# A change to a kernel

A Trainium2 kernel in Tile for eight cores. Each change is traced through the code before it is run; then its result is given, and at the end why.

## The inputs

From the reference program:

~~~python
D_MODEL = 1024
BATCH = 1
SEQ = 512
DEPTH = 1
ATTN_HEADS = 8
ATTN_KV_GROUPS = 2
HEAD_DIM = 64
IDX_HEADS = 4
IDX_DIM = 64
TOPK_MAX = 256
Q_BLOCK = 128
NUM_BUCKETS = 32
MAX_DISTANCE = 128
HGRN_HEADS = 4
HGRN_DIM = 128
HGRN_CHUNK = 64
CONV_W = 512
CONV_K = 3
D_FF = 4 * D_MODEL
ATTN_W = ATTN_HEADS * HEAD_DIM
KV_W = ATTN_KV_GROUPS * HEAD_DIM
HGRN_W = HGRN_HEADS * HGRN_DIM
N_BRANCH = 3
EPS = 1e-6
SPLITS = (ATTN_W, KV_W, KV_W,
          IDX_HEADS * IDX_DIM, IDX_DIM, IDX_HEADS,
          HGRN_W, HGRN_W, HGRN_W, HGRN_W,
          CONV_W, CONV_W, CONV_W,
          N_BRANCH * D_MODEL)
D_IN_PROJ = sum(SPLITS)
kernel_name = "hybrid_dsa_hgrn2_shortconv_block"
_drawn_inputs = setup_float32
def setup_float32(seed: int = 0) -> dict:
    key = jax.random.key(0)
    ks = jax.random.split(key, 16)
    f32 = jnp.float32
    def nrm(k, shape, scale):
        return jax.random.normal(k, shape, f32) * scale
    def gain(k, shape):
        return 1.0 + 0.02 * jax.random.normal(k, shape, f32)
    return {
        'x': nrm(ks[0], (BATCH, SEQ, D_MODEL), 1.0),
        'rel_bias': nrm(ks[1], (NUM_BUCKETS, ATTN_HEADS), 0.5),
        'hgrn_lb': nrm(ks[2], (DEPTH, HGRN_W), 1.0),
        'ln_mix_g': gain(ks[3], (DEPTH, D_MODEL)),
        'w_in': nrm(ks[4], (DEPTH, D_MODEL, D_IN_PROJ), D_MODEL ** -0.5),
        'q_norm_g': gain(ks[5], (DEPTH, HEAD_DIM)),
        'k_norm_g': gain(ks[6], (DEPTH, HEAD_DIM)),
        'hgrn_norm_g': gain(ks[7], (DEPTH, HGRN_DIM)),
        'conv_w': nrm(ks[8], (DEPTH, CONV_K, CONV_W), CONV_K ** -0.5),
        'w_up_attn': nrm(ks[9], (DEPTH, ATTN_W, D_MODEL), ATTN_W ** -0.5),
        'w_up_hgrn': nrm(ks[10], (DEPTH, HGRN_W, D_MODEL), HGRN_W ** -0.5),
        'w_up_conv': nrm(ks[11], (DEPTH, CONV_W, D_MODEL), CONV_W ** -0.5),
        'w_out': nrm(ks[12], (DEPTH, D_MODEL, D_MODEL), D_MODEL ** -0.5),
        'ln_mlp_g': gain(ks[13], (DEPTH, D_MODEL)),
        'w_mlp_up': nrm(ks[14], (DEPTH, D_MODEL, D_FF), D_MODEL ** -0.5),
        'w_mlp_down': nrm(ks[15], (DEPTH, D_FF, D_MODEL), D_FF ** -0.5),
    }
def setup_float32(seed=0):
    import zlib
    import numpy as np
    out = dict(_drawn_inputs(seed))
    spreads = {}
    factors = {'q_norm_g': 8.0, 'k_norm_g': 8.0, 'hgrn_norm_g': 8.0, 'ln_mlp_g': 3.287, 'rel_bias': 5.199}
    for name, (base, spread) in spreads.items():
        noise = np.random.default_rng([zlib.crc32(name.encode()), seed]).standard_normal(out[name].shape)
        drawn = base * np.exp(spread * noise) if base else spread * noise
        out[name] = __import__('jax').numpy.asarray(drawn.astype(out[name].dtype))
    for name, factor in factors.items():
        out[name] = (out[name] * factor).astype(out[name].dtype)
    return out
def setup_inputs():
    return {k: jnp.asarray(v).astype(jnp.bfloat16) for k, v in setup_float32(0).items()}
~~~

## The kernel

This version passes the check below.

~~~python
import math
import numpy as np
import ml_dtypes
import concourse.bass as bass
from concourse import mybir
BF = mybir.dt.bfloat16
F32 = mybir.dt.float32
AF = mybir.ActivationFunctionType
ALU = mybir.AluOpType
AX = mybir.AxisListType
TAGS = {'z1': 'zA', 'z3': 'zA', 'z2': 'zB', 'lk': 'zB', 'oh': 'o2', 'D': 't10', 'hf': 'cj', 'j2': 'cj',
        'ksq': 'g2a', 'qf': 'g2b', 'qsq': 'g2c', 'ikf': 'g2d', 'tm0': 'g2b', 'tm1': 'g2c', 'tm2': 'g2d',
        'kn': 't4a', 'yar': 't4a', 'XK': 't4b', 'aT': 't4b', 'E': 't5', 'wc': 't6a', 'wt': 't6b',
        'x2g': 'bvs', 'yhs': 'hg', 'jo': 'th', 'h2': 's0', 'h2T': 'gt', 'mix': 'wk', 'widx': 't5',  'part0': 'hf32', 'part1': 'g2a', 'part2': 'hf32', 'part3': 'g2a',
        'fr0': 't6a', 'fr1': 't6b', 'fr2': 't5', 'fr3': 'XQ', 'rc0': 'rl0', 'rc1': 'rl1', 'rc2': 'lf', 'rc3': 'o2',
        'wa': 't16', 'wo': 't16', 'MR': 't10', 'yr': 't8c', 'u': 'ccs1', 'hhi': 'pe0', 'hlo': 'pe1', 'hTl': 'pe2', 'kf': 'k2', 'x2': 'k2',
        'rr0': 'zA', 'rr1': 'zB', 'wh': 't8c', 'h2r': 't8c'}
EPS = 1e-6
NEG = -1e30
ALL8 = ("core_a", "core_b", "hbm")
GRP = [list(range(8))]
def input_shard_spec():
    return {
        "x": (None, ALL8, None),
        "w_up_attn": (None, None, ALL8),
        "w_up_hgrn": (None, None, ALL8),
        "w_up_conv": (None, None, ALL8),
        "w_mlp_up": (None, None, ALL8),
        "w_mlp_down": (None, ALL8, None),
        "conv_w": (None, None, ("core_a", "core_b")),
    }
def _bucket(d):
    d = np.maximum(d, 0)
    df = np.maximum(d, 1).astype(np.float32)
    large = 16 + (np.log(df / np.float32(16)) / np.float32(math.log(8.0)) * np.float32(16)).astype(np.int32)
    large = np.minimum(large, 31)
    return np.where(d < 16, d, large)
def _consts():
    bf = ml_dtypes.bfloat16
    c = {}
    c["ident"] = np.eye(128, dtype=bf)
    j = np.arange(1024)
    oh = np.zeros((33, 1024), dtype=np.float32)
    b = _bucket(511 - j)
    for jj in range(512):
        oh[b[jj], jj] = 1.0
    oh[32, 512:] = 1.0
    c["oh"] = oh.astype(bf)
    q = np.arange(64)
    s = np.arange(256)
    cm = np.zeros((8, 128, 256), dtype=np.float32)
    for r in range(8):
        for hf in range(2):
            t = 64 * r + q
            cm[r, hf * 64:(hf + 1) * 64] = np.where((hf * 256 + s)[None, :] <= t[:, None], 0.0, NEG)
    core = np.zeros((8, 128, 264), dtype=np.float32)
    core[:, :, 0:256] = cm
    core[0::2, :, 256] = NEG
    c["core"] = core.astype(bf)
    rep = np.zeros((128, 2, 128), dtype=np.float32)
    for hf in range(2):
        for i in range(2):
            rep[hf * 64 + q, hf, i * 64 + q] = -NEG
    rv = np.zeros((128, 128), dtype=np.float32)
    for i in range(2):
        rv[i * 64 + 63 - q, i * 64 + q] = 1.0
    m = np.zeros((128, 8, 128), dtype=np.float32)
    i = np.arange(128)
    for l in range(7):
        B = 128 >> l
        same = (i[:, None] // B) == (i[None, :] // B)
        m[:, l, :] = same & ((i[:, None] % B) < B // 2) & ((i[None, :] % B) >= B // 2)
    m[:, 7, :] = np.eye(128)
    pm = np.zeros((128, 2, 128), dtype=np.float32)
    for hf in range(2):
        for h2 in range(2):
            pm[hf * 64 + q, 0, h2 * 64 + q] = 1.0
    pm[q, 1, 64 + q] = 1.0
    pf = pm[:, 0, :].copy()
    sel = np.zeros((128, 4, 64), dtype=np.float32)
    for R in range(8):
        for t in range(4):
            for jj in range(16):
                sel[R * 16 + jj, t, 16 * t + jj] = 1.0
    c["cb"] = np.concatenate([pm.reshape(128, 256), rep.reshape(128, 256), rv, sel.reshape(128, 256), m.reshape(128, 1024)], axis=1).astype(bf)
    eye = np.eye(128, dtype=np.float32)
    c["cf"] = np.concatenate([pf, eye, eye[::-1], np.roll(eye, 64, axis=1)], axis=1)
    return c
def kernel(tc, ins, outs):
    nc = tc.nc
    pid = nc.partition_id()
    grp = pid // 2
    half = pid % 2
    C = {k: nc.inline_tensor(v, name="c_" + k) for k, v in _consts().items()}
    sb = tc.sbuf_pool(name="sb", bufs=1)
    pp = tc.psum_pool(name="pp", bufs=1)
    dr = tc.tile_pool(name="dr", bufs=1, space=bass.MemoryType.DRAM)
    V, A, P, T, S = nc.vector, nc.scalar, nc.gpsimd, nc.tensor, nc.sync
    RP = nc.gpsimd
    with sb as pool, pp as psum, dr as dpool, tc.manual_schedule():
        def t(shape, dt, name):
            return pool.tile(shape, dt, name=name, tag=TAGS.get(name, name))
        turn = list(range(8))
        def ps(shape=(128, 512), dt=F32, b=None):
            if b is None:
                b = turn.pop(0)
                turn.append(b)
            return psum.tile(list(shape), dt, name="ps", tag="bank%d" % b)
        def mm(out, lhsT, rhs, start=True, stop=True):
            T.matmul(out, lhsT=lhsT, rhs=rhs, start=start, stop=stop)
        def act(out, in_, func=AF.Copy, **kw):
            A.activation(out=out, in_=in_, func=func, **kw)
        def stt(out, in0, scalar, in1, op0, op1, eng=None):
            (eng or V).scalar_tensor_tensor(out=out, in0=in0, scalar=scalar, in1=in1, op0=op0, op1=op1)
        def tt(out, a, b, op, eng=None):
            (eng or V).tensor_tensor(out=out, in0=a, in1=b, op=op)
        def ts(out, a, s1, op0, eng=None, s2=None, op1=None):
            if op1 is None:
                (eng or V).tensor_scalar(out=out, in0=a, scalar1=s1, scalar2=None, op0=op0)
            else:
                (eng or V).tensor_scalar(out=out, in0=a, scalar1=s1, scalar2=s2, op0=op0, op1=op1)
        class Exchange:
            def __init__(self, stream, outs_):
                self.cm = tc.collective(replica_groups=GRP, shared_outs=outs_, sems=len(outs_), stream=stream)
                self.cc = self.cm.__enter__()
                self.free = list(self.cc.sems)
            def send(self, dst, src, **kw):
                recv = self.free.pop(0)
                inc = self.cc.remote_dma_broadcast_einops(dst, src, remote_sem=recv, **kw)
                self.cc.wait_inc(recv, inc, acquire=[dst])
            def close(self):
                self.cm.__exit__(None, None, None)
        W = ins["w_in"][0].rearrange("(a p) d -> p a d", p=128)
        X = ins["x"][0]
        ident = t([128, 128], BF, "ident")
        xc = t([128, 512], BF, "xc")
        g1 = t([128, 512], BF, "g1")
        g2 = t([128, 512], BF, "g2")
        cf = t([128, 4, 128], F32, "cf")
        pairf, identf, antif, swapf = (cf[:, n] for n in range(4))
        widx = t([128, 8, 324], BF, "widx")
        wa = t([128, 8, 768], BF, "wa")
        wh = t([128, 8, 4, 128], BF, "wh")
        rows = t([16, 128], BF, "rows")
        V.memset(rows[:], 0.0)
        negh = t([128, 16], F32, "negh")
        V.memset(negh[:], -0.5)
        tiny = t([128, 16], F32, "tiny")
        act(tiny[:], negh[:], AF.Square)
        for ch in range(2):
            S.dma_start(out=xc[ch * 64:(ch + 1) * 64, :], in_=X[:, ch * 512:(ch + 1) * 512])
        cfv = C["cf"][:].rearrange("p (a b) -> p a b", a=4)
        A.dma_start(out=cf[:, 0:1], in_=cfv[:, 0:1])
        for ch in range(2):
            A.dma_start(out=g1[ch * 64:(ch + 1) * 64, :], in_=ins["ln_mix_g"][0, ch * 512:(ch + 1) * 512].partition_broadcast(64))
        S.dma_start(out=ident[:], in_=C["ident"][:])
        S.dma_start(out=widx[:], in_=W[:, :, 768:1092])
        def load_wh(n):
            S.dma_start(out=wh[:, :, n, :], in_=W[:, :, bass.ds(grp * 128 + (1092 + 512 * n), 128)])
        load_wh(1)
        oh = t([33, 1024], BF, "oh")
        rbx = t([33, 8], BF, "rbx")
        core = t([128, 264], BF, "core")
        V.memset(rbx[32:33, :], NEG)
        S.dma_start(out=oh[:], in_=C["oh"][:])
        S.dma_start(out=rbx[0:32, :], in_=ins["rel_bias"][:, :])
        S.dma_start(out=core[:], in_=C["core"][bass.ds(pid, 1)].rearrange("a p f -> (a p) f"))
        cmask = core[:, 0:256]
        S.dma_start(out=rows[8:11, :], in_=ins["conv_w"][0])
        for n, nm in ((11, "q_norm_g"), (12, "k_norm_g")):
            S.dma_start(out=rows[n:n + 1, :].rearrange("a (b c) -> a b c", b=2), in_=ins[nm][:, :].unsqueeze(1).to_broadcast([1, 2, 64]))
        hrp = t([128, 9, 8, 64], BF, "hrp")
        P.memset(hrp[:, 0], 0.0)
        ika = t([128, 8, 2, 64], BF, "ika")
        kvr = t([128, 8, 4, 64], BF, "kvr")
        first = Exchange("in", [hrp[:, 1:9], ika[:], kvr[:]])
        onesf = t([128, 256], F32, "onesf")
        P.memset(onesf[:], 1.0)
        selm = t([128, 256], BF, "selm")
        qbd = t([128, 4, 128], BF, "qbd")
        P.memset(qbd[:], 0.0)
        def rpow(dst, src, n, parts=128, inv=1.0, eng=V):
            eng.tensor_scalar(out=dst, in0=src, scalar1=inv, scalar2=EPS, op0=ALU.mult, op1=ALU.add)
            tt(dst, dst, negh[0:parts, 0:n], ALU.pow, RP)
        def hx(k):
            return (k % 4) * 2 + k // 4
        ss1 = t([128, 1], F32, "ss1")
        r1 = t([128, 1], F32, "r1")
        j1 = t([128, 512], BF, "j2")
        act(j1[:], xc[:], AF.Square, accum_out=ss1[:])
        pss1 = ps((128, 1))
        mm(pss1[:], pairf, ss1[:])
        rpow(r1[:], pss1[:], 1, inv=1.0 / 1024)
        hf = t([128, 512], F32, "hf32")
        hhi = t([128, 512], BF, "hhi")
        hlo = t([128, 512], BF, "hlo")
        stt(hhi[:], xc[:], r1[:], g1[:], ALU.mult, ALU.mult)
        stt(hf[:], xc[:], r1[:], g1[:], ALU.mult, ALU.mult)
        tt(hlo[:], hf[:], hhi[:], ALU.subtract)
        hTo = t([128, 8, 64], BF, "hTo")
        hTl = t([128, 8, 64], BF, "hTl")
        for n, (src, dst) in enumerate(((hhi, hTo), (hlo, hTl))):
            p = ps((128, 4, 128), BF)
            for j in range(4):
                T.transpose(p[:, j], src[:, j * 128:(j + 1) * 128], ident[:])
            act(dst[:].rearrange("p (a b) c -> p a (b c)", b=2), p[:])
        first.send(hrp[:, 1:9], hTo[:], repeat="R p b f -> S p R b f")
        pik = ps((128, 64))
        for n in range(16):
            k, src = n // 2, (hTo, hTl)[n % 2]
            for i in range(2):
                mm(pik[i * 64:(i + 1) * 64, :], widx[:, k, 256:320], src[:, hx(k), :], n == 0, n == 15)
        ik2 = t([128, 2, 64], BF, "ik2")
        act(ik2[:, 0], pik[:])
        tt(ik2[:, 1], pik[:], ik2[:, 0], ALU.subtract)
        first.send(ika[:], ik2[:], repeat="R p b f -> S p R b f")
        hw = t([128, 5, 8, 64], BF, "hw")
        P.memset(wa[0:1, 0, 512:513], 0.0)
        piq = ps((128, 2, 64))
        for j in range(2):
            for n in range(16):
                k, src = n // 2, (hTo, hTl)[n % 2]
                mm(piq[:, j], widx[:, k, j * 128:(j + 1) * 128], src[:, hx(k), :], n == 0, n == 15)
        piw = ps((128, 4))
        for n in range(16):
            k, src = n // 2, (hTo, hTl)[n % 2]
            for i in range(2):
                mm(piw[i * 64:(i + 1) * 64, :], src[:, hx(k), :], widx[:, k, 320:324], n == 0, n == 15)
        iw = t([128, 4], F32, "iw")
        iqh = t([128, 2, 64], BF, "iqh")
        iql = t([128, 2, 64], BF, "iql")
        act(iqh[:], piq[:])
        tt(iql[:], piq[:], iqh[:], ALU.subtract)
        act(iw[:], piw[:])
        S.dma_start(out=wa[:, :, 512:768], in_=W[:, :, 512:768])
        S.dma_start(out=hw[:], in_=hrp[:, bass.ds(half * 4, 5)])
        S.dma_start(out=cf[:, 1:4], in_=cfv[:, 1:4])
        S.dma_start(out=wa[:, :, 0:512], in_=W[:, :, 0:512])
        load_wh(0)
        sc = [ps((128, 2, 256)) for _ in range(2)]
        terms = ((iqh, 0), (iql, 0), (iqh, 1))
        for j in range(2):
            for n, (qq, hl) in enumerate(terms):
                for hf_ in range(2):
                    for i in range(2):
                        r = slice(i * 64, (i + 1) * 64)
                        mm(sc[i][hf_ * 64:(hf_ + 1) * 64, j, :], qq[r, j, :], ika[r, hf_ * 4:(hf_ + 1) * 4, hl, :], n == 0, n == 2)
        rl = [t([128, 2, 256], F32, "rl%d" % i) for i in range(2)]
        s0 = t([128, 256], F32, "s0")
        s0b = t([128, 256], F32, "s0b")
        prev = cmask
        for n in range(4):
            j, i = n // 2, n % 2
            act(rl[i][:, j], sc[i][:, j], AF.Relu)
            dst = (s0, s0b)[n % 2]
            stt(dst[:], rl[i][:, j], iw[:, n:n + 1], prev, ALU.mult, ALU.add)
            prev = dst[:]
        top = t([128, 128], F32, "top")
        wk = t([128, 256], F32, "wk")
        def topk():
            cur = s0b
            for r in range(16):
                V.max(out=top[:, r * 8:(r + 1) * 8], in_=cur[:])
                yield
                if r < 15:
                    V.match_replace(out=wk[:], in_to_replace=top[:, r * 8:(r + 1) * 8], in_values=cur[:], imm_value=-3.0e38)
                    cur = wk
                    yield
        rounds = topk()
        def step(n=1):
            for _ in range(n):
                next(rounds, None)
        pz = ps((128, 2, 256))
        for k in range(8):
            mm(pz[:, 0], wh[:, k, 1], hrp[:, 1:5, hx(k), :], k == 0, k == 7)
        cols = t([128, 16], F32, "cols")
        pr2 = ps((128, 16), BF)
        T.transpose(pr2[:], rows[:], ident[0:16, 0:16])
        act(cols[:, 8:16], pr2[:, 8:16])
        gqk = t([128, 1], F32, "gqk")
        stt(gqk[:], cols[:, 11:12], 0.125, cols[:, 12:13], ALU.mult, ALU.mult)
        bvs = t([8, 1024], BF, "bvs")
        for c2 in range(2):
            pb = ps((8, 512))
            mm(pb[:], rbx[:], oh[:, c2 * 512:(c2 + 1) * 512])
            act(bvs[:, c2 * 512:(c2 + 1) * 512], pb[:])
        bvd = dpool.tile([8, 1024], BF, name="bvd")
        A.dma_start(out=bvd[:], in_=bvs[:])
        pkv = ps((128, 256))
        for k in range(8):
            for i in range(2):
                mm(pkv[i * 64:(i + 1) * 64, :], hTo[:, hx(k), :], wa[:, k, 512:768], k == 0, k == 7)
        kvo = t([128, 4, 64], BF, "kvo")
        kf = t([64, 2, 64], F32, "kf")
        kss = t([64, 2], F32, "kss")
        junk = t([64, 64], F32, "junk")
        for g in range(2):
            act(junk[:], pkv[0:64, g * 64:(g + 1) * 64], AF.Square, accum_out=kss[:, g:g + 1])
        act(kf[:].rearrange("p a b -> p (a b)"), pkv[0:64, 0:128])
        act(kvo[:, 2:4].rearrange("p a b -> p (a b)"), pkv[:, 128:256])
        rpow(kss[:], kss[:], 2, 64, inv=1.0 / 64, eng=P)
        kn = t([64, 2, 2, 64], F32, "kn")
        tt(kn[:], kf[:].unsqueeze(2).to_broadcast([64, 2, 2, 64]), kss[:].unsqueeze(2).unsqueeze(3).to_broadcast([64, 2, 2, 64]), ALU.mult, P)
        for k in range(8):
            mm(pz[:, 1], wh[:, k, 1], hw[:, 1:5, hx(k), :], k == 0, k == 7)
        pq = ps((64, 512))
        pqh = ps((128, 256))
        pk = ps((128, 2, 64))
        z1 = t([128, 512], F32, "z1")
        z2 = t([128, 512], F32, "z2")
        z3 = t([128, 512], F32, "z3")
        lf = t([128, 512], F32, "lf")
        tz = t([128, 512], F32, "tz")
        kk = t([128, 512], BF, "kk")
        pzf = pz[:].rearrange("p a b -> p (a b)")
        act(z1[:], pzf, AF.Abs)
        act(z2[:], z1[:], AF.Exp, scale=-1.0)
        for g in range(2):
            T.transpose(pk[:, g], kn[:, g].rearrange("p a b -> p (a b)"), identf[0:64, 0:64])
        act(kvo[:, 0:2], pk[:], scale=gqk[:])
        act(z3[:], z2[:], AF.Ln, bias=1.0)
        for k in range(8):
            mm(pq[:], hTo[:, hx(k), :], wa[:, k, 0:512], k == 0, k == 7)
        for k in range(8):
            mm(pqh[:], wh[:, k, 0], hw[:, 1:5, hx(k), :], k == 0, k == 7)
        step(11)
        stt(lf[:], pzf, 0.0, z3[:], ALU.min, ALU.subtract)
        step()
        G = t([128, 512], F32, "G")
        V.tensor_tensor_scan(out=G[:, 256:512], data0=onesf[:], data1=lf[:, 256:512], initial=0.0, op0=ALU.mult, op1=ALU.add)
        step()
        first.send(kvr[:], kvo[:], repeat="R p b f -> S p R b f")
        P.memset(wh[0:1, 0, 2, 0:1], 0.0)
        load_wh(2)
        load_wh(3)
        wc = t([128, 8, 3, 128], BF, "wc")
        for n in (1, 2, 0):
            S.dma_start(out=wc[:, :, n, :], in_=W[:, :, bass.ds(grp * 128 + (3140 + 512 * n), 128)])
        cb = t([128, 1920], BF, "cb")
        S.dma_start(out=cb[:], in_=C["cb"][:])
        pairm = cb[:, 0:256].rearrange("p (a b) -> p a b", a=2)
        rep = cb[:, 256:512].rearrange("p (a b) -> p a b", a=2)
        rev = cb[:, 512:640]
        sel = cb[:, 640:896].rearrange("p (a b) -> p a b", a=4)
        lmask = cb[:, 896:1920].rearrange("p (a b) -> p a b", a=8)
        bias = t([128, 4, 512], BF, "bias")
        for i in range(2):
            base = bvd[:, bass.ds(448 - pid * 64, 64)]
            src = bass.AP(base.tensor, base.offset + i * 1024, [[1, 64], [2048, 4], [1, 512]])
            S.dma_start(out=bias[i * 64:(i + 1) * 64], in_=src)
        wt = t([128, 8, 3, 128], BF, "wt")
        for n in (1, 2, 0):
            S.dma_start(out=wt[:, :, n, :], in_=W[:, :, bass.ds(pid * 128 + (4676 + 1024 * n), 128)])
        gh = t([128, 128], BF, "gh")
        S.dma_start(out=gh[:], in_=ins["hgrn_norm_g"][0].partition_broadcast(128))
        wu = t([128, 3, 4, 128], BF, "wu")
        for n, nm in ((1, "w_up_hgrn"), (2, "w_up_conv"), (0, "w_up_attn")):
            S.dma_start(out=wu[:, n], in_=ins[nm][0].rearrange("(a p) d -> p a d", p=128))
        for ch in range(2):
            S.dma_start(out=g2[ch * 64:(ch + 1) * 64, :], in_=ins["ln_mlp_g"][0, ch * 512:(ch + 1) * 512].partition_broadcast(64))
        first.close()
        ident2 = t([128, 128], BF, "ident2")
        P.tensor_scalar(out=ident2[:], in0=ident[:], scalar1=2.0, scalar2=None, op0=ALU.mult)
        qf = t([64, 512], F32, "qf")
        qss = t([64, 8], F32, "qss")
        for g in range(8):
            act(junk[:], pq[:, g * 64:(g + 1) * 64], AF.Square, accum_out=qss[:, g:g + 1])
        act(qf[:], pq[:])
        act(tz[:], pzf, AF.Tanh, scale=0.5)
        act(kk[:], tz[:], scale=-0.5, bias=0.5)
        qh = t([128, 256], BF, "qh")
        act(qh[:], pqh[:])
        D = t([128, 10, 256], F32, "D")
        E = t([128, 10, 256], BF, "E")
        XK = t([128, 8, 256], BF, "XK")
        XQ = t([128, 9, 256], BF, "XQ")
        Gw = G[:, 256:512]
        kkb = kk[:, 256:512].unsqueeze(1)
        qhb = qh[:].unsqueeze(1)
        def decay(l, eng):
            B = 256 >> l
            gv = Gw.rearrange("p (n b) -> p n b", b=B)
            dv = D[:, l].rearrange("p (n b) -> p n b", b=B)
            h = B // 2
            gm = gv[:, :, h - 1:h].to_broadcast([128, 256 // B, h])
            tt(dv[:, :, 0:h], gm, gv[:, :, 0:h], ALU.subtract, eng)
            if eng is V:
                step()
            tt(dv[:, :, h:B], gv[:, :, h:B], gm, ALU.subtract, eng)
            if eng is V:
                step()
        act(E[:, 8], Gw, AF.Exp)
        decay(4, P)
        decay(5, P)
        decay(6, V)
        decay(7, V)
        rpow(qss[:], qss[:], 8, 64, inv=1.0 / 64, eng=P)
        qn = t([64, 8, 64], BF, "qn")
        tt(qn[:], qf[:].rearrange("p (h d) -> p h d", h=8), qss[:].unsqueeze(2).to_broadcast([64, 8, 64]), ALU.mult, P)
        act(E[:, 4:8], D[:, 4:8], AF.Exp)
        pih = ps((128, 2, 128))
        for a in range(2):
            for k in range(8):
                for rr in range(2):
                    mm(pih[rr * 64:(rr + 1) * 64, a], hrp[:, 1 + 2 * a + rr, hx(k), :], wh[:, k, 2], k == 0, k == 7)
        ih = t([128, 2, 128], BF, "ih")
        iv = t([128, 2, 128], BF, "iv")
        act(ih[:], pih[:])
        piw2 = ps((128, 2, 256))
        for a in range(2):
            for k in range(8):
                for rr in range(2):
                    mm(piw2[rr * 64:(rr + 1) * 64, a], hw[:, 1 + 2 * a + rr, hx(k), :], wh[:, k, 2:4].rearrange("p a b -> p (a b)"), k == 0, k == 7)
        for l in (0, 1):
            decay(l, V)
        tt(XK[:, 4:8], E[:, 4:8], kkb.to_broadcast([128, 4, 256]), ALU.mult, P)
        V.tensor_tensor_scan(out=G[:, 0:256], data0=onesf[:], data1=lf[:, 0:256], initial=0.0, op0=ALU.mult, op1=ALU.add)
        step()
        for l in (2, 3):
            decay(l, V)
        act(E[:, 0:4], D[:, 0:4], AF.Exp)
        act(iv[:], piw2[:, :, 0:128])
        hg = t([128, 2, 128], F32, "hg")
        act(hg[:], piw2[:, :, 128:256])
        th = t([128, 2, 128], F32, "th")
        act(th[:], hg[:], AF.Tanh, scale=0.5)
        flagf = t([128, 1], F32, "flagf")
        P.tensor_copy(out=flagf[:], in_=core[:, 256:257])
        tt(D[:, 9], G[:, 255:256].to_broadcast([128, 256]), G[:, 0:256], ALU.subtract, P)
        kd = t([128, 256], BF, "kd")
        vb = t([128, 4, 128], BF, "vb")
        pcs = []
        for n in (1, 2):
            p = ps((128, 258))
            for k in range(8):
                mm(p[:, 0:2], wc[:, k, n], hw[:, 0, hx(k), 62:64], k == 0, k == 7)
            for k in range(8):
                mm(p[:, 2:258], wc[:, k, n], hw[:, 1:5, hx(k), :], k == 0, k == 7)
            c = t([128, 258], F32, "ccs%d" % n)
            act(c[:], p[:])
            pcs.append(c)
            if n == 1:
                act(E[:, 9], D[:, 9], AF.Exp, bias=flagf[:])
                tt(kd[:], kk[:, 0:256], E[:, 9], ALU.mult, P)
                for rr in range(2):
                    r = slice(rr * 64, (rr + 1) * 64)
                    act(vb[r], kvr[r, rr::2, 2:4, :].rearrange("p a b c -> p a (b c)"))
        pcb = ps((128, 256))
        for k in range(8):
            mm(pcb[:], wc[:, k, 0], hw[:, 1:5, hx(k), :], k == 0, k == 7)
        cbs = t([128, 256], F32, "cbs")
        act(cbs[:], pcb[:])
        ub = t([128, 258], BF, "ub")
        tt(ub[:], pcs[0][:], pcs[1][:], ALU.mult, P)
        wdg = t([128, 3, 128], BF, "wdg")
        for n in range(3):
            P.tensor_scalar(out=wdg[:, n], in0=ident[:], scalar1=cols[:, 8 + n:9 + n], scalar2=None, op0=ALU.mult)
        pqt = ps((128, 4, 64), BF)
        for j in range(4):
            T.transpose(pqt[:, j, :], qn[:, 2 * j:2 * j + 2, :].rearrange("p a b -> p (a b)"), ident[0:64, 0:64])
        act(qbd[0:64, :, 0:64], pqt[0:64])
        act(qbd[64:128, :, 64:128], pqt[64:128])
        sgg = t([128, 2, 128], F32, "sgg")
        sg = t([128, 2, 128], F32, "sg")
        tt(XQ[:, 4:9], E[:, 4:9], qhb.to_broadcast([128, 5, 256]), ALU.mult)
        step()
        tt(XK[:, 0:4], E[:, 0:4], kkb.to_broadcast([128, 4, 256]), ALU.mult)
        step()
        tt(XQ[:, 0:4], E[:, 0:4], qhb.to_broadcast([128, 4, 256]), ALU.mult)
        step()
        pLs = [ps(b=n) for n in range(4)]
        for j in range(4):
            mm(pLs[j][:], qbd[:, j], kvr[:, :, j // 2, :], True, False)
        MP = t([128, 2, 8, 128], BF, "MP")
        MR = t([128, 4, 4, 128], BF, "MR")
        hb = t([128, 2, 256], BF, "hb")
        lb = t([128, 128], BF, "lb")
        def levels(w, h4):
            c = slice(w * 128, (w + 1) * 128)
            p = ps((128, 4, 128), b=4 + w * 2 + h4)
            for l4 in range(4):
                l = h4 * 4 + l4
                if l < 7:
                    mm(p[:, l4], XK[:, l + 1, c], XQ[:, l + 1, c])
                else:
                    mm(p[:, l4], kk[:, 256 + w * 128:384 + w * 128], qh[:, c])
            act(MR[:, w * 2 + h4], p[:])
            tt(MP[:, w, h4 * 4:(h4 + 1) * 4], MR[:, w * 2 + h4], lmask[:, h4 * 4:(h4 + 1) * 4], ALU.mult, P)
        for h4 in (1, 0):
            for w in range(2):
                levels(w, h4)
        pst = ps((128, 2, 256), b=4)
        for a in range(2):
            mm(pst[:, a], kd[:, a * 128:(a + 1) * 128], XQ[:, 8, :])
        act(hb[:], pst[:])
        pst = ps((128, 384), b=5)
        mm(pst[:, 0:128], XK[:, 0, 0:128], XQ[:, 0, 128:256])
        act(lb[:], pst[:, 0:128])
        for n in range(3):
            mm(pst[:, 128:384], wdg[:, n], ub[:, n:n + 256], n == 0, n == 2)
        for j in range(4):
            mm(pLs[j][:], rev, bias[:, j], False, False)
        stt(sg[:], th[:], 1.0, hg[:], ALU.add, ALU.mult)
        step()
        stt(sgg[:], sg[:], 0.5, gh[:].unsqueeze(1).to_broadcast([128, 2, 128]), ALU.mult, ALU.mult)
        step(40)
        yhc = t([128, 2, 256], BF, "yhc")
        yr = t([128, 8, 2, 256], BF, "yr")
        yar = t([128, 8, 4, 64], BF, "yar")
        mixr = t([128, 8, 64], BF, "mixr")
        mid = Exchange("mid", [yr[:], yar[:], mixr[:]])
        tau = t([128, 3, 512], F32, "tau")
        pg = {}
        todo = [(b, k) for b in (1, 2, 0) for k in range(8)]
        gate_bank = {1: 7, 2: 4, 0: 7}
        def gates(n):
            for b, k in todo[:n]:
                if k == 0:
                    pg[b] = ps(b=gate_bank[b])
                mm(pg[b][:], wt[:, k, b], hrp[:, 1:9, hx(k), :], k == 0, k == 7)
                if k == 7:
                    act(tau[:, b], pg[b][:], AF.Tanh, scale=0.5)
            del todo[:n]
        pm = ps((128, 512), b=6)
        T.transpose(pm[:, 0:128], top[:], swapf)
        tsw = t([128, 128], F32, "tsw")
        V.tensor_copy(out=tsw[:], in_=pm[:, 0:128])
        T.transpose(pm[:, 128:256], tsw[:], antif)
        jk = t([128, 128], F32, "jk")
        thr = t([128, 1], F32, "thr")
        tt(jk[:], pm[:, 128:256], top[:], ALU.max)
        V.tensor_reduce(out=thr[:], in_=jk[:], axis=AX.X, op=ALU.min)
        gt = t([128, 256], BF, "ltb")
        eq = t([128, 256], BF, "eq")
        cnt = t([128, 2], F32, "cnt")
        V.tensor_scalar(out=eq[:], in0=s0b[:], scalar1=thr[:], scalar2=None, op0=ALU.is_equal, op1=ALU.add, accum_out=cnt[:, 1:2])
        V.tensor_scalar(out=gt[:], in0=s0b[:], scalar1=thr[:], scalar2=None, op0=ALU.is_gt, op1=ALU.add, accum_out=cnt[:, 0:1])
        cntb = t([128, 2], BF, "cntb")
        V.tensor_copy(out=cntb[:], in_=cnt[:])
        gates(4)
        mm(pm[:, 256:257], pairm[:, 0, :], cntb[:, 0:1], True, False)
        mm(pm[:, 256:257], pairm[:, 1, :], cntb[:, 1:2], False, True)
        tr = t([128, 256], BF, "tr")
        V.tensor_tensor_scan(out=tr[:], data0=onesf[:], data1=eq[:], initial=0.0, op0=ALU.mult, op1=ALU.add)
        nd = t([128, 1], F32, "nd")
        act(nd[:], pm[:, 256:257], scale=-1.0, bias=128.0)
        tt(yhc[:, 1], cbs[:], pst[:, 128:384], ALU.mult)
        se = t([128, 256], BF, "se")
        stt(se[:], tr[:], nd[:], eq[:], ALU.is_le, ALU.mult)
        stt(selm[:], gt[:], -1.0, se[:], ALU.add, ALU.add)
        oss = t([128, 2], F32, "oss")
        yh = t([128, 2, 128], BF, "yh")
        jo = t([128, 2, 128], F32, "jo")
        pov = ps((128, 2, 128), b=5)
        for w in range(2):
            lst = [(MP[:, w, l], iv[:, w]) for l in range(8)]
            lst += [(hb[:, a, w * 128:(w + 1) * 128], ih[:, a]) for a in range(2)]
            if w == 1:
                lst.append((lb[:], iv[:, 0]))
            for n, (l_, r_) in enumerate(lst):
                mm(pov[:, w], l_, r_, n == 0, n == len(lst) - 1)
        for w in range(2):
            act(jo[:, w], pov[:, w], AF.Square, accum_out=oss[:, w:w + 1])
        rpow(oss[:], oss[:], 2, inv=1.0 / 128, eng=P)
        yat = t([128, 4, 64], BF, "yat")
        dgs, pes, sms, pbs = {}, {}, {}, {}
        def smax(j):
            pL = pLs[j]
            mx = pool.tile([128, 1], F32, name="mx%d" % j)
            V.tensor_reduce(out=mx[:], in_=pL[:], axis=AX.X, op=ALU.max, negate=True)
            pes[j] = t([128, 512], BF, "pe%d" % j)
            sms[j] = pool.tile([128, 1], F32, name="sm%d" % j)
            act(pes[j][:], pL[:], AF.Exp, bias=mx[:], accum_out=sms[j][:])
        def norm(j):
            sm = sms[j]
            V.reciprocal(out=sm[:], in_=sm[:])
            dgs[j] = t([128, 128], BF, "dgs%d" % j)
            ts(dgs[j][:], ident[:], sm[:], ALU.mult)
        def probs(j):
            pT = ps((128, 4, 128), b=j)
            for c in range(4):
                mm(pT[:, c], pes[j][:, c * 128:(c + 1) * 128], dgs[j][:])
            pbs[j] = t([128, 4, 128], BF, "pb%d" % j)
            return pT
        def values(j):
            g = j // 2
            for c in range(4):
                for i in range(2):
                    mm(pyT[i * 64:(i + 1) * 64, j, :], vb[:, c, g * 64:(g + 1) * 64], pbs[j][:, c, i * 64:(i + 1) * 64], c == 0, c == 3)
        for j in range(4):
            for hf_ in range(2):
                mm(pLs[j][:, hf_ * 256:(hf_ + 1) * 256], rep[:, hf_], selm[:], False, hf_ == 1)
        smax(0)
        smax(1)
        for w in range(2):
            stt(yh[:, w], pov[:, w], oss[:, w:w + 1], sgg[:, w], ALU.mult, ALU.mult)
        smax(2)
        gates(4)
        pyt = ps((128, 256), BF, b=6)
        for w in range(2):
            T.transpose(pyt[:, w * 128:(w + 1) * 128], yh[:, w], ident[:])
        act(yhc[:, 0], pyt[:])
        mid.send(yr[:], yhc[:], repeat="R p b f -> S p R b f")
        wo = t([128, 8, 1024], BF, "wo")
        wov = ins["w_out"][0].rearrange("(a p) d -> p a d", p=128)
        P.memset(wo[0:1, 0, 0:1], 0.0)
        S.dma_start(out=wo[:, 0:4], in_=wov[:, 0:4])
        norm(0)
        p0 = probs(0)
        V.tensor_copy(out=pbs[0][:], in_=p0[:])
        smax(3)
        norm(1)
        p1 = probs(1)
        act(pbs[1][:], p1[:])
        pyT = ps((128, 4, 64), b=5)
        values(0)
        norm(2)
        p2 = probs(2)
        V.tensor_copy(out=pbs[2][:], in_=p2[:])
        values(1)
        norm(3)
        p3 = probs(3)
        act(pbs[3][:, 0:2], p3[:, 0:2])
        V.tensor_copy(out=pbs[3][:, 2:4], in_=p3[:, 2:4])
        values(2)
        values(3)
        act(yat[:], pyT[:])
        mid.send(yar[:], yat[:], repeat="R p b f -> S p R b f")
        wmu = t([128, 8, 512], BF, "wmu")
        P.memset(wo[0:1, 4, 0:1], 0.0)
        P.memset(wmu[0:1, 0, 0:1], 0.0)
        S.dma_start(out=wo[:, 4:8], in_=wov[:, 4:8])
        S.dma_start(out=wmu[:], in_=ins["w_mlp_up"][0].rearrange("(a p) d -> p a d", p=128))
        gates(24)
        tm = [t([128, 512], F32, "tm%d" % b) for b in range(3)]
        def warm(n):
            p = ps()
            for _ in range(n):
                mm(p[:], wmu[:, 0, 0:128], wmu[:, 1, :])
        for b in (1, 2):
            p = ps()
            for k in range(4):
                mm(p[:], wu[:, b, k], yr[:, 2 * k:2 * k + 2, b - 1, :], k == 0, k == 3)
            stt(tm[b][:], tau[:, b], 1.0, p[:], ALU.add, ALU.mult)
        tt(tm[1][:], tm[1][:], tm[2][:], ALU.add)
        p = ps()
        for k in range(4):
            mm(p[:], wu[:, 0, k], yar[:, :, k, :], k == 0, k == 3)
        stt(tm[0][:], tau[:, 0], 1.0, p[:], ALU.add, ALU.mult)
        mix = t([128, 512], BF, "mix")
        tt(mix[:], tm[0][:], tm[1][:], ALU.add)
        mid.send(mixr[:], mix[:], rearrange="R p (S t) -> S p R t")
        wmd = t([128, 4, 1024], BF, "wmd")
        P.memset(wmd[0:1, 0, 0:1], 0.0)
        S.dma_start(out=wmd[:], in_=ins["w_mlp_down"][0].rearrange("(a p) d -> p a d", p=128))
        mid.close()
        h2r = t([128, 2, 8, 4, 64], BF, "h2r")
        rcs = [t([128, 4, 256], BF, "rc%d" % c) for c in range(4)]
        frs = [t([64, 8, 256], BF, "fr%d" % c) for c in range(4)]
        fin = Exchange("fin", [h2r[:, 0], h2r[:, 1]] + [r[:] for r in rcs] + [f[:] for f in frs])
        px = ps()
        mm(px[:], ident2[:], xc[:], True, False)
        warm(8)
        for k in range(8):
            for ch in range(2):
                mm(px[ch * 64:(ch + 1) * 64, :], mixr[:, k, :], wo[:, k, ch * 512:(ch + 1) * 512], False, k == 7)
        x2 = t([128, 512], F32, "x2")
        x2g = t([128, 512], F32, "x2g")
        j2 = t([128, 512], BF, "j2")
        ss2 = t([128, 1], F32, "ss2")
        act(j2[:], px[:], AF.Square, scale=0.5, accum_out=ss2[:])
        stt(x2g[:], px[:], 0.5, g2[:], ALU.mult, ALU.mult)
        pss = ps((128, 1))
        mm(pss[:], pairf, ss2[:])
        warm(4)
        r2 = t([128, 1], F32, "r2")
        rpow(r2[:], pss[:], 1, inv=1.0 / 1024)
        h2 = t([128, 512], BF, "h2")
        ts(h2[:], x2g[:], r2[:], ALU.mult)
        act(x2[:], px[:], scale=0.5)
        h2T = t([128, 4, 2, 64], BF, "h2T")
        for jj in range(2):
            ph2 = ps((128, 2, 128), BF)
            for j in range(2):
                T.transpose(ph2[:, j], h2[:, (2 * jj + j) * 128:(2 * jj + j + 1) * 128], ident[:])
            dst = h2T[:, 2 * jj:2 * jj + 2].rearrange("p a b c -> p a (b c)")
            if jj == 0:
                act(dst, ph2[:])
            else:
                V.tensor_copy(out=dst, in_=ph2[:])
            fin.send(h2r[:, jj], h2T[:, 2 * jj:2 * jj + 2].rearrange("p a b c -> p (a b) c"), repeat="R p b f -> S p R b f")
        warm(10)
        aT = t([128, 4, 512], BF, "aT")
        pf = [ps() for _ in range(4)]
        for jj in range(2):
            for f in range(4):
                for n in range(4):
                    j, h_ = 2 * jj + n // 2, n % 2
                    mm(pf[f][:], wmu[:, h_ * 4 + j, f * 128:(f + 1) * 128], h2r[:, jj, :, n, :], jj == 0 and n == 0, jj == 1 and n == 3)
        for f in range(4):
            rr = t([128, 512], F32, "rr%d" % (f % 2))
            ts(rr[:], pf[f][:], 0.0, ALU.max)
            act(aT[:, f].rearrange("p (u s j) -> p s u j", u=4, s=8), rr[:].rearrange("p (s u j) -> p s u j", u=4, s=8), AF.Square)
        ov = outs[0][0].rearrange("(r t) c -> t r c", t=64)
        def down_half(c, u2):
            p = ps((128, 2, 256))
            for u in range(2):
                for f in range(4):
                    u4 = u2 * 2 + u
                    mm(p[:, u], aT[:, f, u4 * 128:(u4 + 1) * 128], wmd[:, f, c * 256:(c + 1) * 256], f == 0, f == 3)
            if u2 == 0:
                parts[c] = t([128, 4, 256], BF, "part%d" % c)
                act(parts[c][:, 0:2], p[:])
            else:
                V.tensor_copy(out=parts[c][:, 2:4], in_=p[:])
                fin.send(rcs[c][:], parts[c][:], rearrange="R (S j) a c -> S (R j) a c")
        def down_first():
            pd = [ps((128, 256)) for _ in range(4)]
            parts[0] = t([128, 4, 256], BF, "part0")
            for f in range(4):
                for u4 in range(4):
                    mm(pd[u4][:], aT[:, f, u4 * 128:(u4 + 1) * 128], wmd[:, f, 0:256], f == 0, f == 3)
            for u4 in range(4):
                if u4 % 2 == 0:
                    act(parts[0][:, u4], pd[u4][:])
                else:
                    V.tensor_copy(out=parts[0][:, u4], in_=pd[u4][:])
            fin.send(rcs[0][:], parts[0][:], rearrange="R (S j) a c -> S (R j) a c")
        parts = {}
        fos = [t([128, 256], BF, "fo%d" % c) for c in range(2)]
        def total(c):
            r = slice((c // 2) * 64, (c // 2 + 1) * 64)
            p = ps((128, 256))
            for u4 in range(4):
                mm(p[r, :], sel[:, u4, :], rcs[c][:, u4, :], u4 == 0, u4 == 3)
            fo = fos[c % 2][r, :]
            tt(fo, p[r, :], x2[r, (c % 2) * 256:(c % 2 + 1) * 256], ALU.add)
            fr = frs[c]
            fin.send(fr[:], fo, repeat="R p f -> S p R f")
            S.dma_start(out=ov[:, :, c * 256:(c + 1) * 256], in_=fr[:])
        down_first()
        down_half(1, 0)
        down_half(1, 1)
        down_half(2, 0)
        total(0)
        down_half(2, 1)
        down_half(3, 0)
        total(1)
        down_half(3, 1)
        total(2)
        total(3)
        fin.close()
~~~

## The check

Each version is built for the chip and then run in the instruction-level simulator with its race detector on. The run must end, and the outputs must be finite and agree with the reference within bounds. A version can fail by a data race, a semaphore race, a deadlock, NaN or inf, wrong values, a read of memory that it has not written, or a refusal by the build. The simulator fills memory that was never written with NaN and refuses most reads of bytes that still belong to an earlier tile. Tile gives a tile its slot at its first write; tiles of one tag take their slots in the order in which the code first writes them, while other ready work may be reordered; a deadlock over slots is found when the kernel is built. The race detector takes semaphore waits and drains, with what follows from them, as order. Queue order serves between TensorE's matmuls and transposes, except in the row-tile case below; on another engine it does not order a compute instruction's write after an earlier compute instruction's read, whatever the distance. It also counts as data races, when nothing orders them, two engines on one PSUM bank and 32-partition quadrant, reads included; two matmuls from different row tiles of one tiling mode into one bank and quadrant; and two Pool instructions in which different Q7 cores both read or both write the same 16 partitions, the cores being counted from each operand's start partition. A wait on an engine's compute instruction covers its earlier compute instructions. Most reads of SBUF or PSUM bytes last written under another tensor's name are refused, padding included.

## Change 1, to the kernel above

~~~diff
--- before.py
+++ after.py
@@ -315,10 +315,13 @@
         pzf = pz[:].rearrange("p a b -> p (a b)")
         act(z1[:], pzf, AF.Abs)
         act(z2[:], z1[:], AF.Exp, scale=-1.0)
+        act(tz[:], pzf, AF.Tanh, scale=0.5)
         for g in range(2):
             T.transpose(pk[:, g], kn[:, g].rearrange("p a b -> p (a b)"), identf[0:64, 0:64])
         act(kvo[:, 0:2], pk[:], scale=gqk[:])
         act(z3[:], z2[:], AF.Ln, bias=1.0)
+        act(tiny[:], negh[:], AF.Exp)
+        act(kk[:], tz[:], scale=-0.5, bias=0.5)
         for k in range(8):
             mm(pq[:], hTo[:, hx(k), :], wa[:, k, 0:512], k == 0, k == 7)
         for k in range(8):
@@ -333,6 +336,8 @@
         P.memset(wh[0:1, 0, 2, 0:1], 0.0)
         load_wh(2)
         load_wh(3)
+        gh = t([128, 128], BF, "gh")
+        S.dma_start(out=gh[:], in_=ins["hgrn_norm_g"][0].partition_broadcast(128))
         wc = t([128, 8, 3, 128], BF, "wc")
         for n in (1, 2, 0):
             S.dma_start(out=wc[:, :, n, :], in_=W[:, :, bass.ds(grp * 128 + (3140 + 512 * n), 128)])
@@ -351,8 +356,6 @@
         wt = t([128, 8, 3, 128], BF, "wt")
         for n in (1, 2, 0):
             S.dma_start(out=wt[:, :, n, :], in_=W[:, :, bass.ds(pid * 128 + (4676 + 1024 * n), 128)])
-        gh = t([128, 128], BF, "gh")
-        S.dma_start(out=gh[:], in_=ins["hgrn_norm_g"][0].partition_broadcast(128))
         wu = t([128, 3, 4, 128], BF, "wu")
         for n, nm in ((1, "w_up_hgrn"), (2, "w_up_conv"), (0, "w_up_attn")):
             S.dma_start(out=wu[:, n], in_=ins[nm][0].rearrange("(a p) d -> p a d", p=128))
@@ -361,13 +364,16 @@
         first.close()
         ident2 = t([128, 128], BF, "ident2")
         P.tensor_scalar(out=ident2[:], in0=ident[:], scalar1=2.0, scalar2=None, op0=ALU.mult)
+        wdg = t([128, 3, 128], BF, "wdg")
+        for n in range(3):
+            P.tensor_scalar(out=wdg[:, n], in0=ident[:], scalar1=cols[:, 8 + n:9 + n], scalar2=None, op0=ALU.mult)
+        flagf = t([128, 1], F32, "flagf")
+        P.tensor_copy(out=flagf[:], in_=core[:, 256:257])
         qf = t([64, 512], F32, "qf")
         qss = t([64, 8], F32, "qss")
         for g in range(8):
             act(junk[:], pq[:, g * 64:(g + 1) * 64], AF.Square, accum_out=qss[:, g:g + 1])
         act(qf[:], pq[:])
-        act(tz[:], pzf, AF.Tanh, scale=0.5)
-        act(kk[:], tz[:], scale=-0.5, bias=0.5)
         qh = t([128, 256], BF, "qh")
         act(qh[:], pqh[:])
         D = t([128, 10, 256], F32, "D")
@@ -401,16 +407,14 @@
         pih = ps((128, 2, 128))
         for a in range(2):
             for k in range(8):
-                for rr in range(2):
-                    mm(pih[rr * 64:(rr + 1) * 64, a], hrp[:, 1 + 2 * a + rr, hx(k), :], wh[:, k, 2], k == 0, k == 7)
+                mm(pih[:, a], hrp[:, 1 + 2 * a:3 + 2 * a, hx(k), :], wh[:, k, 2], k == 0, k == 7)
         ih = t([128, 2, 128], BF, "ih")
         iv = t([128, 2, 128], BF, "iv")
         act(ih[:], pih[:])
         piw2 = ps((128, 2, 256))
         for a in range(2):
             for k in range(8):
-                for rr in range(2):
-                    mm(piw2[rr * 64:(rr + 1) * 64, a], hw[:, 1 + 2 * a + rr, hx(k), :], wh[:, k, 2:4].rearrange("p a b -> p (a b)"), k == 0, k == 7)
+                mm(piw2[:, a], hw[:, 1 + 2 * a:3 + 2 * a, hx(k), :], wh[:, k, 2:4].rearrange("p a b -> p (a b)"), k == 0, k == 7)
         for l in (0, 1):
             decay(l, V)
         tt(XK[:, 4:8], E[:, 4:8], kkb.to_broadcast([128, 4, 256]), ALU.mult, P)
@@ -418,17 +422,19 @@
         step()
         for l in (2, 3):
             decay(l, V)
-        act(E[:, 0:4], D[:, 0:4], AF.Exp)
         act(iv[:], piw2[:, :, 0:128])
         hg = t([128, 2, 128], F32, "hg")
         act(hg[:], piw2[:, :, 128:256])
         th = t([128, 2, 128], F32, "th")
         act(th[:], hg[:], AF.Tanh, scale=0.5)
-        flagf = t([128, 1], F32, "flagf")
-        P.tensor_copy(out=flagf[:], in_=core[:, 256:257])
         tt(D[:, 9], G[:, 255:256].to_broadcast([128, 256]), G[:, 0:256], ALU.subtract, P)
         kd = t([128, 256], BF, "kd")
         vb = t([128, 4, 128], BF, "vb")
+        pqt = ps((128, 4, 64), BF)
+        for j in range(4):
+            T.transpose(pqt[:, j, :], qn[:, 2 * j:2 * j + 2, :].rearrange("p a b -> p (a b)"), ident[0:64, 0:64])
+        act(qbd[0:64, :, 0:64], pqt[0:64])
+        act(qbd[64:128, :, 64:128], pqt[64:128])
         pcs = []
         for n in (1, 2):
             p = ps((128, 258))
@@ -440,6 +446,7 @@
             act(c[:], p[:])
             pcs.append(c)
             if n == 1:
+                act(E[:, 0:4], D[:, 0:4], AF.Exp)
                 act(E[:, 9], D[:, 9], AF.Exp, bias=flagf[:])
                 tt(kd[:], kk[:, 0:256], E[:, 9], ALU.mult, P)
                 for rr in range(2):
@@ -452,14 +459,6 @@
         act(cbs[:], pcb[:])
         ub = t([128, 258], BF, "ub")
         tt(ub[:], pcs[0][:], pcs[1][:], ALU.mult, P)
-        wdg = t([128, 3, 128], BF, "wdg")
-        for n in range(3):
-            P.tensor_scalar(out=wdg[:, n], in0=ident[:], scalar1=cols[:, 8 + n:9 + n], scalar2=None, op0=ALU.mult)
-        pqt = ps((128, 4, 64), BF)
-        for j in range(4):
-            T.transpose(pqt[:, j, :], qn[:, 2 * j:2 * j + 2, :].rearrange("p a b -> p (a b)"), ident[0:64, 0:64])
-        act(qbd[0:64, :, 0:64], pqt[0:64])
-        act(qbd[64:128, :, 64:128], pqt[64:128])
         sgg = t([128, 2, 128], F32, "sgg")
         sg = t([128, 2, 128], F32, "sg")
         tt(XQ[:, 4:9], E[:, 4:9], qhb.to_broadcast([128, 5, 256]), ALU.mult)
@@ -468,9 +467,6 @@
         step()
         tt(XQ[:, 0:4], E[:, 0:4], qhb.to_broadcast([128, 4, 256]), ALU.mult)
         step()
-        pLs = [ps(b=n) for n in range(4)]
-        for j in range(4):
-            mm(pLs[j][:], qbd[:, j], kvr[:, :, j // 2, :], True, False)
         MP = t([128, 2, 8, 128], BF, "MP")
         MR = t([128, 4, 4, 128], BF, "MR")
         hb = t([128, 2, 256], BF, "hb")
@@ -486,9 +482,13 @@
                     mm(p[:, l4], kk[:, 256 + w * 128:384 + w * 128], qh[:, c])
             act(MR[:, w * 2 + h4], p[:])
             tt(MP[:, w, h4 * 4:(h4 + 1) * 4], MR[:, w * 2 + h4], lmask[:, h4 * 4:(h4 + 1) * 4], ALU.mult, P)
-        for h4 in (1, 0):
-            for w in range(2):
-                levels(w, h4)
+        for w in range(2):
+            levels(w, 1)
+        pLs = [ps(b=n) for n in range(4)]
+        for j in range(4):
+            mm(pLs[j][:], qbd[:, j], kvr[:, :, j // 2, :], True, False)
+        for w in range(2):
+            levels(w, 0)
         pst = ps((128, 2, 256), b=4)
         for a in range(2):
             mm(pst[:, a], kd[:, a * 128:(a + 1) * 128], XQ[:, 8, :])
@@ -537,7 +537,7 @@
         V.tensor_scalar(out=gt[:], in0=s0b[:], scalar1=thr[:], scalar2=None, op0=ALU.is_gt, op1=ALU.add, accum_out=cnt[:, 0:1])
         cntb = t([128, 2], BF, "cntb")
         V.tensor_copy(out=cntb[:], in_=cnt[:])
-        gates(4)
+        gates(6)
         mm(pm[:, 256:257], pairm[:, 0, :], cntb[:, 0:1], True, False)
         mm(pm[:, 256:257], pairm[:, 1, :], cntb[:, 1:2], False, True)
         tr = t([128, 256], BF, "tr")
@@ -548,6 +548,7 @@
         se = t([128, 256], BF, "se")
         stt(se[:], tr[:], nd[:], eq[:], ALU.is_le, ALU.mult)
         stt(selm[:], gt[:], -1.0, se[:], ALU.add, ALU.add)
+        gates(2)
         oss = t([128, 2], F32, "oss")
         yh = t([128, 2, 128], BF, "yh")
         jo = t([128, 2, 128], F32, "jo")
@@ -592,9 +593,9 @@
                 mm(pLs[j][:, hf_ * 256:(hf_ + 1) * 256], rep[:, hf_], selm[:], False, hf_ == 1)
         smax(0)
         smax(1)
+        smax(2)
         for w in range(2):
             stt(yh[:, w], pov[:, w], oss[:, w:w + 1], sgg[:, w], ALU.mult, ALU.mult)
-        smax(2)
         gates(4)
         pyt = ps((128, 256), BF, b=6)
         for w in range(2):
@@ -605,25 +606,18 @@
         wov = ins["w_out"][0].rearrange("(a p) d -> p a d", p=128)
         P.memset(wo[0:1, 0, 0:1], 0.0)
         S.dma_start(out=wo[:, 0:4], in_=wov[:, 0:4])
-        norm(0)
-        p0 = probs(0)
-        V.tensor_copy(out=pbs[0][:], in_=p0[:])
         smax(3)
-        norm(1)
-        p1 = probs(1)
-        act(pbs[1][:], p1[:])
+        for j in range(4):
+            norm(j)
+        pTs = [probs(j) for j in range(4)]
+        act(pbs[0][:], pTs[0][:])
+        V.tensor_copy(out=pbs[1][:], in_=pTs[1][:])
+        act(pbs[2][:], pTs[2][:])
+        V.tensor_copy(out=pbs[3][:, 2:4], in_=pTs[3][:, 2:4])
+        act(pbs[3][:, 0:2], pTs[3][:, 0:2])
         pyT = ps((128, 4, 64), b=5)
-        values(0)
-        norm(2)
-        p2 = probs(2)
-        V.tensor_copy(out=pbs[2][:], in_=p2[:])
-        values(1)
-        norm(3)
-        p3 = probs(3)
-        act(pbs[3][:, 0:2], p3[:, 0:2])
-        V.tensor_copy(out=pbs[3][:, 2:4], in_=p3[:, 2:4])
-        values(2)
-        values(3)
+        for j in range(4):
+            values(j)
         act(yat[:], pyT[:])
         mid.send(yar[:], yat[:], repeat="R p b f -> S p R b f")
         wmu = t([128, 8, 512], BF, "wmu")
@@ -631,19 +625,21 @@
         P.memset(wmu[0:1, 0, 0:1], 0.0)
         S.dma_start(out=wo[:, 4:8], in_=wov[:, 4:8])
         S.dma_start(out=wmu[:], in_=ins["w_mlp_up"][0].rearrange("(a p) d -> p a d", p=128))
-        gates(24)
         tm = [t([128, 512], F32, "tm%d" % b) for b in range(3)]
         def warm(n):
             p = ps()
             for _ in range(n):
                 mm(p[:], wmu[:, 0, 0:128], wmu[:, 1, :])
+        gates(4)
         for b in (1, 2):
-            p = ps()
+            p = ps(b=b)
             for k in range(4):
                 mm(p[:], wu[:, b, k], yr[:, 2 * k:2 * k + 2, b - 1, :], k == 0, k == 3)
+            if b == 1:
+                gates(24)
             stt(tm[b][:], tau[:, b], 1.0, p[:], ALU.add, ALU.mult)
         tt(tm[1][:], tm[1][:], tm[2][:], ALU.add)
-        p = ps()
+        p = ps(b=3)
         for k in range(4):
             mm(p[:], wu[:, 0, k], yar[:, :, k, :], k == 0, k == 3)
         stt(tm[0][:], tau[:, 0], 1.0, p[:], ALU.add, ALU.mult)
~~~

### Trace

1. Hunks in order.
- a: `tz` (Tanh of `pzf`) and `kk` move up, and `act(tiny[:], negh[:], AF.Exp)` is new.
- b, c: the `gh` tile and its DMA move ahead of `wc`.
- d: `wdg` and `flagf` move to just after `first.close()`. The old `tz`/`kk` lines go.
- e: `pih` and `piw2` use one 128-column stationary operand instead of two 64-column ones.
- f: `act(E[:, 0:4], ...)` moves into the `n == 1` trip, the old `flagf` goes, and `pqt`/`qbd` move above the `pcs` loop.
- g: `pLs` moves between `levels(w, 1)` and `levels(w, 0)`.
- h: gates split as 6, 2, 4, 4, 24.
- i: `smax(2)` goes before `yh`.
- j: norm/probs/values are regrouped, with new copy engines.
- k: the up-projection tiles take explicit banks 1, 2, 3.

2. Hunk a. Does `tz` read PSUM that is ready? `pz` is filled by `mm(pz[:, 0]...)` and `mm(pz[:, 1]...)`, both written above. `tz`, `kk` and `tiny` have no entry in `TAGS` and no other name maps to them, so no slot is shared. `tz` and `kk` are made before the first activation here. `tiny` is `[128, 16]` F32, and `negh` was set by `V.memset(negh[:], -0.5)` and is only read since. Exp(-0.5) is finite and nobody reads `tiny`. `z3` takes tag `zA` after `z1`, whose last reader is the `z2` line, earlier on ACT. The V line `stt(lf[:], pzf, ...)` reads bank 0 as ACT does, but it is one tile, and Tile orders same-bank pairs of two engines. This hunk leaves nothing open.

3. Hunks b to d. `gh` has its own tag and its reader `sgg` comes far later. `wdg` reads `cols[:, 8:11]`, written by `act(cols[:, 8:16], pr2[:, 8:16])` well before, and `ident`. `flagf` reads `core`, loaded at the start. The `wdg` and `flagf` lines are Pool instructions on SBUF starting at partition 0, so each core keeps its own 16 partitions. Could Pool stall in a circle? `wdg` needs only an early ACT write, and the following `decay(4, P)` needs `G`, which V writes before `first.send(kvr...)`. No cycle forms.

4. Hunk e. Is `hrp[:, 1 + 2*a:3 + 2*a, hx(k), :]` the same data? For a=0 it takes slots 1, 2; for a=1 slots 3, 4 of 9. With `hw` these are 1..4 of 5. Its shape is [128, 2, 64] with free steps 512 and 1, so 128 columns, and column rr*64+b goes to output partition rr*64+b. That matches the old `pih[rr * 64:(rr + 1) * 64, a]`. The output is 128 partitions by 128 (or 256) fp32 columns inside one 2 KiB bank.
Does the `a=1` start disturb `a=0`? The Trainium skill's PSUM page says `first_mm` clears bits, not data, and the a=0 chain is finished at k=7.
Is a two-dimensional free pattern legal as stationary operand? The SBUF page gives an operand as one start address and step/num pairs of a 4-D layout, with partitions from dim 0. The step of 512 fits 16 bits and dim 0 is one row. The skill shows no shape rule against it, though the builder's own check is not printed. This stays a small residual risk.

5. Rotating banks. By count: `pss1` 0, the two h transposes 1, 2, `pik` 3, `piq` 4, `piw` 5, `sc` 6, 7, `pz` 0, `pr2` 1, `pb` 2, 3, `pkv` 4, `pq` 5, `pqh` 6, `pk` 7, `pih` 0, `piw2` 1. Now `pqt` 2, `p`(n=1) 3, `p`(n=2) 4, `pcb` 5. The earlier tenants have their readers above: `pb` into `bvs`, `pkv` into `kvo`/`kf`, `pq` into `qf`/`qss`. Each new tenant can start.

6. Hunk f. Who writes `E[:, 0:4]` before a read? `XK[:, 0:4]` and `XQ[:, 0:4]` stand after the loop, and the activation is in the first trip. `D[:, 0:4]` is filled by `decay` on V earlier. `MR` shares tag `t10` with `D`; the last readers of `D` are the E[0:4] and E[9] lines, ahead of `act(MR...)` on ACT. `pqt` needs `qn`, whose Pool chain needs `qss` from ACT lines above; PE waiting there blocks no producer of `qn`. `qbd` corners off the diagonal keep their memset zero.

7. Hunk g. `levels(0,1)` takes bank 4+0+1 = 5 after `pcb`, released by `act(cbs...)`; `levels(1,1)` takes 7 after `pk`, released by the `kvo` line. `pLs` 0..3 follow `pih`, `piw2`, `pqt`, `p`(n=1), all read by earlier ACT lines (`ih`, `iv`/`hg`, `qbd`, `c`). `levels(0,0)` takes 4 after `p`(n=2), and `levels(1,0)` takes 6 after `pqh`. The `bias` matmuls with start False still follow the starting ones. No slot circle.

8. Hunk h. `todo` has 24 entries. `gates(6)` runs b=1 k=0..5 in bank 7. `gates(2)` runs k=6, 7 and then Tanh into `tau[:, 1]`. The third call runs b=2 k=0..3 in bank 4, whose former `pst` was read by `act(hb...)`. The fourth runs k=4..7 and `tau[:, 2]`. `gates(24)` takes the last 8 (b=0), bank 7 again, after the `tau[:, 1]` activation released it. Do open chains meet another start in their bank? Between the halves of b=2, PE writes banks 6, 0..3 and 5 only. In the up-projection, trip b=1 reads `tau[:, 1]`; b=2 reads the finished `tau[:, 2]`; the later `tm[0]` line reads `tau[:, 0]`, written in trip 1.

9. Hunks i and j. `yh` after `smax(2)` only reorders V; bank 5's `pov` is still read before `pyT`. `probs(j)` reuses bank j, whose `pLs[j]` is last read by `smax(j)`, and all four precede it. `dgs`, `pe`, `pb` and `sm` have a tag per j. Is bank 3 read by two engines at once? V takes `[:, 2:4]`, ACT takes `[:, 0:2]` of one tile, and Tile serializes that pair. Each of the four `pbs` is fully written before `values(j)`. `vb` was written in the n=1 trip.

10. Hunk k. Bank 1 held `pTs[1]` (read by V), bank 2 `pTs[2]` (read by ACT), bank 3 `pTs[3]` (read by both). The rotation now gives `px` 6, `warm` 7, `pss` 0, `warm` 1, `ph2` 2, 3, `warm` 4, `pf` 5, 6, 7, 0. Bank 6 had `pyt`, read into `yhc`; bank 7 had the b=0 gate, read into `tau`. `px` stays open while `warm(8)` starts in bank 7, so its bits survive. `pf[1]` in bank 6 waits for `act(x2...)`, earlier on ACT.
Could cores wait in a ring? PE waits for `yr` before `gates(24)`, but each core's `yr` and `yar` sends are written before that point and need no b=0 gate.

11. Weighing. No race, stale slot, lost chain or cycle appears, and arithmetic is unchanged. The riskiest new access is the two-step stationary operand of `pih`/`piw2`, closed by the slice `1 + 2*a:3 + 2*a` giving the same 128 columns in order and by the step/num operand layout. The forecast is that the version passes.

Verdict before the run: it passes the check (chance of passing: 88 in 100).

### Result

The version was refused by the build.

~~~text
AssertionError: matmul: the stationary operand (lhsT) lowers to [[4608, 128], [512, 2], [1, 64]], which must be a [K, M] pattern with exactly one free dimension (got 3 dims including the partition dim); slice or rearrange lhsT so its free dims merge (the compiler back end: "RHS AP can only have one free dimension")
~~~

## Trying a fix

Step 4 left exactly this open as a residual risk. The message prices `hrp[:, 1 + 2 * a:3 + 2 * a, hx(k), :]`: row 9·8·64 = 4608, slot step 512, two runs of 64. They cannot merge. `hw` repeats the slip with row 2560. A repair needs one free dimension per stationary operand.

~~~diff
--- before.py
+++ after.py
@@ -408,5 +408,6 @@
         for a in range(2):
             for k in range(8):
-                mm(pih[:, a], hrp[:, 1 + 2 * a:3 + 2 * a, hx(k), :], wh[:, k, 2], k == 0, k == 7)
+                for rr in range(2):
+                    mm(pih[rr * 64:(rr + 1) * 64, a], hrp[:, 1 + 2 * a + rr, hx(k), :], wh[:, k, 2], k == 0, k == 7)
         ih = t([128, 2, 128], BF, "ih")
         iv = t([128, 2, 128], BF, "iv")
@@ -415,5 +416,6 @@
         for a in range(2):
             for k in range(8):
-                mm(piw2[:, a], hw[:, 1 + 2 * a:3 + 2 * a, hx(k), :], wh[:, k, 2:4].rearrange("p a b -> p (a b)"), k == 0, k == 7)
+                for rr in range(2):
+                    mm(piw2[rr * 64:(rr + 1) * 64, a], hw[:, 1 + 2 * a + rr, hx(k), :], wh[:, k, 2:4].rearrange("p a b -> p (a b)"), k == 0, k == 7)
         for l in (0, 1):
             decay(l, V)
~~~

Each stationary operand becomes 64 adjacent columns of one slot, so one free dimension remains. The two halves write quadrants 0-1 and 2-3, so a start in one half leaves the other's bits alone, as in the passing kernel. No tile, bank or buffer is added. The remaining risk is a fault elsewhere in the change that the refusal hid, such as a slot circle in the reordered `pLs` or gate banks; a recount of the banks finds none. Chance of passing: 90 in 100.

The patched version passed the check.

The run confirms that the stationary operands were the fault and that the rest of the change passes the check with them split; no other hunk was tested alone, and the patched version was not run on a chip. The patch cures the fault and adds no order beyond that of the passing kernel. It gives up hunk e, the merged operands. Copying each pair of slots into an SBUF tile with 128 adjacent columns could keep them (not run).

## Why change 1 failed

The rule comes from the build's message: a matmul's `lhsT` must be a [K, M] pattern with one free dimension. Two free dimensions count as one only where the outer step equals the inner step times the inner count, and adjacent slots of `hrp` or `hw` lie further apart than one run is long. Before the change the `rr` loop protected these lines: it indexed one slot per matmul, which leaves a single contiguous run.

On a chip. The build refuses this version, so no program exists and nothing reaches a chip.

The trace in hindsight. Step 4 went wrong. It asked the right question, "Is a two-dimensional free pattern legal as stationary operand?", and even gave the free steps, then answered from the SBUF page's general 4-D operand layout. That layout says what an operand can encode, not what a matmul accepts for its weights, so it could not close the question. The step kept "a small residual risk", which step 11 nevertheless called closed.

The kernel before the change hinted at the rule. Where a stationary operand is sliced over two free dimensions they are adjacent, as in `qn[:, 2 * j:2 * j + 2, :].rearrange("p a b -> p (a b)")`, while strided slices such as `hrp[:, 1:5, hx(k), :]` appear only as the moving operand. The `rr` loop split exactly the operand that would not merge.

The moves of banks and gates followed in steps 5, 7 and 8 are all in the patched version, which passed.

To carry over. When a change widens a matmul's `lhsT` by slicing one more dimension, write out its [step, count] list and check that the free dimensions merge into one (outer step equal to inner step times inner count); a strided pattern that serves as the moving operand does not show that it serves as the stationary one.
